# A change to a kernel

A Trainium2 kernel in raw Bass. Each change is traced through the code before it is run; then its result is given, and at the end why.

## The inputs

From the reference program:

~~~python
D_MODEL = 2048
BATCH = 1
SEQ = 256
DEPTH = 2
DEC_BATCH = 8
DEC_SEQ = 4
PAST_LEN = 2048
PAGE_SIZE = 128
N_MIXERS = 2
N_S5_LAYERS = (DEPTH + N_MIXERS - 1) // N_MIXERS
N_LRU_LAYERS = DEPTH // N_MIXERS
S5_GROUP = 16
S5_GROUPS = D_MODEL // S5_GROUP
S5_STATE = 64
S5_DT_MIN = 1e-3
S5_DT_MAX = 1e-1
D_RNN = D_MODEL
LRU_HEADS = 8
LRU_BLOCK = D_RNN // LRU_HEADS
CONV_WIDTH = 4
LRU_C = 8.0
LRU_MIN_RAD = 0.9
LRU_MAX_RAD = 0.999
PEER_HEADS = 8
N_KEYS = 128
N_EXPERTS = N_KEYS * N_KEYS
D_KEY = 256
D_HALF = D_KEY // 2
TOPK = 16
PEER_TOKEN_BLOCK = 128
RMS_EPS = 1e-6
kernel_name = "s5_rglru_peer_hybrid_step"
~~~

The reference program's inputs, by name, type and shape:

~~~text
x_prompt: float32 [1, 256, 2048]
x_sample: float32 [8, 4, 2048]
state_s5_re: float32 [1, 8, 128, 64]
state_s5_im: float32 [1, 8, 128, 64]
state_lru_h: float32 [1, 8, 2048]
state_lru_conv: float32 [1, 8, 3, 2048]
norm_mix: float32 [2, 2048]
norm_ffn: float32 [2, 2048]
norm_final: float32 [2048]
s5_lam_re: float32 [1, 128, 64]
s5_lam_im: float32 [1, 128, 64]
s5_log_dt: float32 [1, 128]
s5_b_re: float32 [1, 128, 64, 16]
s5_b_im: float32 [1, 128, 64, 16]
s5_c_re: float32 [1, 128, 16, 64]
s5_c_im: float32 [1, 128, 16, 64]
s5_d: float32 [1, 2048]
s5_w_glu: float32 [1, 2048, 2048]
s5_b_glu: float32 [1, 2048]
lru_w_in: float32 [1, 2048, 4096]
lru_conv_w: float32 [1, 4, 2048]
lru_conv_b: float32 [1, 2048]
lru_w_a: float32 [1, 8, 256, 256]
lru_b_a: float32 [1, 8, 256]
lru_w_i: float32 [1, 8, 256, 256]
lru_b_i: float32 [1, 8, 256]
lru_lam: float32 [1, 2048]
lru_w_out: float32 [1, 2048, 2048]
peer_w_q: float32 [2, 2048, 2048]
peer_sub_keys: float32 [2, 8, 2, 128, 128]
peer_u: float32 [2, 16384, 2048]
peer_v: float32 [2, 16384, 2048]
~~~

## The kernel

This version passes the check below. Parts that the changes do not touch are left out, as marked.

~~~python
from contextlib import ExitStack
import concourse.bass as bass
from concourse import mybir
F32 = mybir.dt.float32
I32 = mybir.dt.int32
U32 = mybir.dt.uint32
ALU = mybir.AluOpType
ACT = mybir.ActivationFunctionType
AX_X = mybir.AxisListType.X
P = 128
D = 2048
KT = D // P
SEQ = 256
SB, ST = 8, 4
NS = SB * ST
NT = SEQ + NS
TILES = 3
COPIES = P // NS
BANK = 512
GROUP = 4
PI = 3.14159265358979
TWO_PI_LOW = 6.283185
ROUND = 12582912.0
EPS = 1e-6
LOWEST = -3.0e38
# ... lines 26 to 36 stand in the diff
ROUNDS_OF = [PICKS // RING, PICKS // RING, PICKS // COPIES // RING]
ROUND_AT = [0, PICKS // RING, 2 * PICKS // RING]
ROUNDS = COLS // RING
V_D, V_BGLU, V_CW, V_CB, V_BA, V_BI, V_LAM, V_N = 0, 1, 2, 6, 7, 8, 9, 10
def token_cols(t):
    return slice(t * P, (t + 1) * P) if t < 2 else slice(SEQ, NT)
class Steps:
    def __init__(self):
        self.base, self.i, self.per, self.n = 0, 0, 0, 0
    def enter(self, i, per):
        self.base, self.i, self.per, self.n = self.base + self.n, i, per, 0
    def leave(self, rounds):
        assert self.n == self.per, (self.n, self.per)
        self.base, self.i, self.per, self.n = self.base + rounds * self.per, 0, 0, 0
# ... lines 51 to 57 stand in the diff
        def sb(name, shape, dt=F32):
            return ctx.enter_context(nc.sbuf_tensor(name, shape, dt))
        def sem(name):
            return ctx.enter_context(nc.semaphore(name))
        X = sb("X", [P, TILES, D])
        HN = sb("HN", [P, TILES, D])
        HT = sb("HT", [P, KT, NT])
        W = sb("W", [P, WRING, D])
        GB = sb("GB", [P, 2, D])
# ... lines 67 to 70 left out
        iota = sb("iota", [P, SEQ])
# ... lines 72 to 74 left out
        ps = ctx.enter_context(nc.psum_tensor("ps", [P, 8, BANK], F32))
        hn_flat = HN[:].rearrange("p a b -> p (a b)")
        def view(at, n, base=None):
            return (arena if base is None else base)[:, at:at + n]
        YT = view(0, KT * NT).rearrange("p (k n) -> p k n", k=KT)
        SSO = view(4608, 1024).rearrange("p (c q b) -> p c q b", c=2, q=S5_Q)
        S0 = view(5632, 1024).rearrange("p (c q b) -> p c q b", c=2, q=S5_Q)
        par = [view(6656 + 68 * n, 68) for n in range(24)]
        BC = view(8320, 1024).rearrange("p (h c n) -> p h c n", h=2, c=4)
        BX = view(9344, 256).rearrange("p (c n) -> p c n", c=2)
        BT = view(9600, 256).rearrange("p (c n) -> p c n", c=2)
# ... lines 86 to 88 left out
        BSF = view(10368, 512).rearrange("p (h c n) -> p h c n", h=2, c=2)
        SF = view(10880, 128).rearrange("p (c q) -> p c q", c=2)
        PT = view(11008, 512).rearrange("p (n m) -> p n m", n=4)
        UX = view(11520, QK * NT).rearrange("p (q n) -> p q n", q=QK)
# ... lines 93 to 97 left out
        PRY = hn_flat[:, 4096:5120].rearrange("p (q t) -> p q t", q=QK)
        vecs = view(21888, 192)
        SIG = view(17792, 4 * NT).rearrange("p (n m) -> p n m", n=4)
        OT0 = view(13056, KT * NT).rearrange("p (k n) -> p k n", k=KT)
        REP0 = view(18944, D)
        GT = view(0, KT * NT).rearrange("p (k n) -> p k n", k=KT)
        XC = view(4608, KT * NT).rearrange("p (k n) -> p k n", k=KT)
        XBP = view(9216, KT * (SEQ + 3)).rearrange("p (k n) -> p k n", k=KT)
        XBS = view(9216 + KT * (SEQ + 3), KT * SB * 7).rearrange("p (k b n) -> p k b n", k=KT, b=SB)
        TH = view(9216, KT * NT).rearrange("p (k n) -> p k n", k=KT)
        RA = view(14256, KT * NT).rearrange("p (k n) -> p k n", k=KT)
        IG = hn_flat[:, 0:KT * NT].rearrange("p (k n) -> p k n", k=KT)
        LIN = view(18864, 512)
        LCONV = view(18864, 384).rearrange("p (k b n) -> p k b n", k=KT, b=SB)
        LH0 = view(18864 + 384, 128).rearrange("p (k b) -> p k b", k=KT)
        LOUT = view(19376, 576)
        LT = view(19952, 128).rearrange("p (k b) -> p k b", k=KT)
        LS = [view(20080 + 16 * n, 16) for n in range(8)]
# ... lines 116 to 137 stand in the diff
        GG = view(20864, 384)
        AV = view(21248, 384)
        WG = view(21632, 384)
        A8 = view(22016, RING)
        x_in = [sem(f"x_in{t}") for t in range(TILES)]
        small_in = sem("small_in")
        s5_in = sem("s5_in")
        lru_in_sem = sem("lru_in_sem")
        gain_in = sem("gain_in")
        consts = sem("consts")
        slab_in = [sem(f"slab_in{r}") for r in range(WRING)]
        slab_done = sem("slab_done")
        bank_read = sem("bank_read")
        norm_sq, norm_v, norm_rt, norm_h = sem("norm_sq"), sem("norm_v"), sem("norm_rt"), sem("norm_h")
        norm_tp, norm_ht = sem("norm_tp"), sem("norm_ht")
        glu_out = sem("glu_out")
        mix_rep, mix_tp, mix_x = sem("mix_rep"), sem("mix_tp"), sem("mix_x")
        vstep, pstep, astep = sem("vstep"), sem("pstep"), sem("astep")
        s5_pa, s5_pv = sem("s5_pa"), sem("s5_pv")
        s5_b_in, s5_c_in = [sem("s5_b_in0"), sem("s5_b_in1")], [sem("s5_c_in0"), sem("s5_c_in1")]
        s5_bx, s5_bt, s5_btc, s5_ux = sem("s5_bx"), sem("s5_bt"), sem("s5_btc"), sem("s5_ux")
        s5_cn, s5_dd, s5_bu, s5_bur = sem("s5_cn"), sem("s5_dd"), sem("s5_bu"), sem("s5_bur")
        s5_bsc, s5_bsd, s5_prod, s5_f = sem("s5_bsc"), sem("s5_bsd"), sem("s5_prod"), sem("s5_f")
        s5_tab, s5_p, s5_y, s5_yg = sem("s5_tab"), sem("s5_p"), sem("s5_y"), sem("s5_yg")
        s5_sf, s5_zero, stores = sem("s5_sf"), sem("s5_zero"), sem("stores")
        y_stored, top_go, pool_go = sem("y_stored"), sem("top_go"), sem("pool_go")
        lru_pad, lru_xb, lru_xc, lru_st = sem("lru_pad"), sem("lru_xb"), sem("lru_xc"), sem("lru_st")
# ... lines 165 to 171 stand in the diff
        dots, act_g, peer_acc, peer_sum, peer_x = sem("dots"), sem("act_g"), sem("peer_acc"), sem("peer_sum"), sem("peer_x")
        block = ctx.enter_context(nc.Block())
        @block.sync
        def _(sp):
            for t in range(TILES):
                sp.dma_start(X[:, t, :], x[t]).then_inc(x_in[t], 16)
            def s5_bc_tile(i, h, first):
                k = 2 * i + h
                for part, slot_in, used in ((0, s5_b_in, s5_bx), (1, s5_c_in, s5_y)):
                    if not first:
                        sp.wait_ge(used, k - 1)
                    sp.dma_start(BC[:, h, 2 * part:2 * part + 2, :].rearrange("p c n -> p (c n)"),
                                 s5_bc[bass.ds(k, 1), :, 2 * P * part:2 * P * (part + 1)].rearrange("a p n -> p (a n)")
# ... lines 185 to 187 left out
            for r in range(WRING):
                sp.dma_start(W[:, r, :], slabs[r]).then_inc(slab_in[r], 16)
# ... lines 190 to 192 left out
            with sp.Fori(1, SLABS // WRING) as g:
                for r in range(WRING):
                    sp.wait_ge(slab_done, g * WRING + (r - WRING + 1))
                    sp.dma_start(W[:, r, :], slabs[bass.ds(g * WRING + r, 1)].rearrange("a p n -> p (a n)")).then_inc(slab_in[r], 16)
            for n in range(SLABS // WRING * WRING, SLABS):
                sp.wait_ge(slab_done, n - WRING + 1)
                sp.dma_start(W[:, n % WRING, :], slabs[n]).then_inc(slab_in[n % WRING], 16)
# ... lines 200 to 203 left out
            sp.dma_start(ys_out, HN[0:NS, 2, :]).then_inc(y_stored, 16)
            sp.wait_ge(y_stored, 16 * 3)
        @block.gpsimd
        def _(pool):
            st = Steps()
            for n in range(2):
                pool.dma_start(GB[:, n, :], norms[n:n + 1, :].partition_broadcast(P)).then_inc(gain_in, 16)
# ... lines 211 to 218 left out
            pool.wait_ge(pstep, st.next())
# ... lines 220 to 230 left out
            def discrete_b(i, h, first):
# ... lines 232 to 237 left out
                for n, (c, e) in enumerate([(0, 0), (1, 1), (0, 1), (1, 0)]):
                    ins = nc.gpsimd.tensor_tensor(t[n], b[c], f[e], ALU.mult)
# ... lines 240 to 246 left out
            def sample_states(i, h):
# ... lines 248 to 253 left out
                for step in range(ST):
                    for n, (c, e) in enumerate([(0, 0), (1, 1), (0, 1), (1, 0)]):
                        ins = nc.gpsimd.tensor_tensor(t[n], a[c], s[e], ALU.mult)
                    ins.then_inc(pstep, 1)
                    pool.wait_ge(pstep, st.next())
                    nc.gpsimd.tensor_tensor(t[0], t[0], t[1], ALU.subtract)
                    nc.gpsimd.tensor_tensor(t[2], t[2], t[3], ALU.add).then_inc(pstep, 1)
                    pool.wait_ge(pstep, st.next())
                    s = [BS[:, h, c, :, :, step] for c in range(2)]
                    nc.gpsimd.tensor_tensor(s[0], s[0], t[0], ALU.add)
                    ins = nc.gpsimd.tensor_tensor(s[1], s[1], t[2], ALU.add)
                    if step < ST - 1:
                        ins.then_inc(pstep, 1)
                        pool.wait_ge(pstep, st.next())
                        pool.sem_inc(pool_go, 1)
                ins.then_inc(s5_bsd, 1)
                pool.wait_ge(s5_bsd, k + 1)
                pool.sem_inc(pool_go, 1)
                for c in range(2):
                    ins = nc.gpsimd.tensor_copy(SSO[:, c, bass.ds(k * QK, QK), :], s[c])
                ins.then_inc(pstep, 1)
                pool.wait_ge(pstep, st.next())
            def s5_tile(i, h, first=False, last=False):
# ... lines 277 to 280 left out
                if not last:
                    if not first:
                        pool.wait_ge(s5_y, 2 * i + h)
                        pool.sem_inc(pool_go, 1)
# ... lines 285 to 292 left out
            with pool.Fori(1, KT // 2 - 1) as i:
                st.enter(i - 1, 2 * per_tile)
                s5_tile(i, 0)
                s5_tile(i, 1)
            st.leave(KT // 2 - 2)
            s5_tile(KT // 2 - 1, 0)
            s5_tile(KT // 2 - 1, 1, last=True)
            pool.dma_start(s5s_out, SSO[:].rearrange("p c q b -> p (c q b)")).then_inc(stores, 16)
# ... lines 301 to 307 stand in the diff
                    pool.dma_start(GB[:, n % 2, :], norms[n:n + 1, :].partition_broadcast(P)).then_inc(gain_in, 16)
                pool.wait_ge(picks_ready, layer + 1)
                for table, base in ((experts_u[layer], 2 * layer * ROUNDS), (experts_v[layer], (2 * layer + 1) * ROUNDS)):
                    with pool.Fori(0, ROUNDS) as i:
                        for r in range(RING):
                            pool.wait_ge(row_used, i * RING + (base * RING + r + 1))
                            nc.gpsimd.tensor_copy(ixs[:, r:r + 1], GI[:, bass.ds(i * RING + r, 1)]).then_inc(index_set, 1)
                            pool.wait_ge(index_set, i * RING + (base * RING + r + 1))
                            pool.sem_inc(gather_go, 1)
                            pool.indirect_dma_start(ring[:, r, :], None, table,
                                                    bass.IndirectOffsetOnAxis(ap=ixs[:, r:r + 1], axis=0)).then_inc(row_in[r], 16)
            gathers(0)
            pool.wait_ge(peer_x, 1)
            pool.dma_start(LIN, lru_in).then_inc(lru_in_sem, 16)
            nc.gpsimd.memset(XBP[:, :, 0:3], 0.0).then_inc(lru_pad, 1)
            pool.wait_ge(lru_in_sem, 16)
            nc.gpsimd.tensor_copy(XBS[:, :, :, 0:3], LCONV).then_inc(lru_pad, 1)
            pool.wait_ge(lru_hs, 1)
# ... lines 326 to 331 stand in the diff
            def norm_transposes(j):
                for t in range(TILES):
                    pe.wait_ge(norm_h, 3 * j + t + 1)
                    rows = P if t < 2 else NS
                    for g in range(GROUP):
# ... lines 337 to 339 left out
                        for e in range(4):
                            k = 4 * g + e
                            mm = nc.tensor.transpose(ps[:, 2 + n % 2, rows * e:rows * (e + 1)],
                                                     HN[0:rows, t, P * k:P * (k + 1)], ident[0:rows, 0:rows])
                        mm.then_inc(norm_tp, 1)
            def product(slab, n0, groups, rhs):
                with pe.Fori(0, groups) as g:
                    for r in range(GROUP):
                        slot = (slab + r) % WRING
                        pe.wait_ge(slab_in[slot], g * 16 + 16 * ((slab + r) // WRING + 1))
                        pe.wait_ge(bank_read, g * GROUP + (n0 + r + 1))
                        for k in range(KT):
                            mm = nc.tensor.matmul(ps[:, r % 2, 0:NT], W[:, slot, P * k:P * (k + 1)], rhs[:, k, :],
                                                  start=(k == 0), stop=(k == KT - 1))
                        mm.then_inc(slab_done, 1)
            def mixer_out(o, src, rep):
                for t in range(TILES):
                    if t == 2:
                        pe.wait_ge(mix_rep, o + 1)
                    for g in range(GROUP):
                        n = 12 * o + 4 * t + g
                        if n >= 2:
                            pe.wait_ge(mix_x, n - 1)
                        for e in range(4):
                            k = 4 * g + e
# ... lines 365 to 387 stand in the diff
                    mm = nc.tensor.matmul(ps[:, 4 + c, :], repsum[:], ACC[:, BANK * c:BANK * (c + 1)], start=True, stop=True)
                mm.then_inc(peer_sum, 1)
            pe.wait_ge(consts, 2)
            norm_transposes(0)
            def s5_in_part(i, h, first):
# ... lines 393 to 395 left out
                for c in range(2):
                    mm = nc.tensor.transpose(ps[:, 4, P * c:P * (c + 1)], BX[:, c, :], ident[:])
                mm.then_inc(s5_bt, 1)
# ... lines 399 to 402 left out
                for c in range(2):
                    for e in range(2):
                        nc.tensor.matmul(ps[:, 2 * c + e, :], BT[:, c, :], UX[:, 2 * e:2 * e + 2, 0:SEQ],
                                         start=True, stop=True)
                    mm = nc.tensor.matmul(ps[:, 6, P * c:P * (c + 1)], BT[:, c, :], UX[:, :, SEQ:NT],
                                          start=True, stop=True)
                mm.then_inc(s5_bu, 1)
            def s5_out_part(k, h):
# ... lines 411 to 419 left out
                for q in range(QK):
                    rows = slice(QC * q, QC * (q + 1))
                    cr, ci = BC[:, h, 2, rows], CN[:, h, rows]
                    for n, c in enumerate((cr, cr, ci, ci)):
                        nc.tensor.matmul(ps[rows, 5, 0:SEQ], c, PR[n][:, q, :], start=False, stop=(n == 3), skip_group_check=True)
                    for n, c in enumerate((cr, ci)):
                        mm = nc.tensor.matmul(ps[rows, 7, 0:NS], c, BSF[:, h, n, NS * q:NS * (q + 1)], start=False,
                                              stop=(n == 1), skip_group_check=True)
                mm.then_inc(s5_y, 1)
# ... lines 429 to 431 left out
            with pe.Fori(1, KT // 2) as i:
                for h in range(2):
                    s5_in_part(i, h, False)
                    s5_out_part(2 * i + (h - 1), 1 - h)
            s5_out_part(KT - 1, 1)
            pe.wait_ge(s5_yg, KT)
            product(SLAB_GLU, 0, 4, YT)
            pe.wait_ge(glu_out, GROUP + 16)
# ... lines 440 to 447 stand in the diff
            product(SLAB_XB, 32, 4, HT)
            pe.wait_ge(lru_xc, 1)
            pe.wait_ge(bank_read, 48 + 2)
            for s in range(4):
                slot = (SLAB_GATE + s) % WRING
                pe.wait_ge(slab_in[slot], 16 * ((SLAB_GATE + s) // WRING + 1))
                for b in range(8):
# ... lines 455 to 458 left out
                    for e in range(2):
                        at = P * (2 * b + e)
                        mm = nc.tensor.matmul(ps[:, n % 2, 0:NT], W[:, slot, at:at + P], XC[:, 2 * head + e, :],
                                              start=(e == 0), stop=(e == 1))
                    mm.then_inc(gate_mm, 1)
                pe.drain().then_inc(slab_done, 1)
            pe.wait_ge(gate_ev, 32)
            product(SLAB_IN, 48, 4, HT)
            pe.wait_ge(lru_y, 1)
            product(SLAB_OUT, 64, 4, GT)
            pe.wait_ge(bank_read, 80 + 2)
# ... lines 470 to 477 stand in the diff
            act.dma_start(CH[:].rearrange("p v k -> p (v k)"), chan).then_inc(small_in, 16)
            act.dma_start(vecs, s5_vec).then_inc(s5_in, 16)
            act.dma_start(S0[:].rearrange("p c q b -> p (c q b)"), s5_h0).then_inc(s5_in, 16)
            act.sem_inc(bank_read, 2)
            A = nc.scalar.activation
            ast = Steps()
            def norm_tile(j, t):
                layer = j // 2 - 1
# ... lines 486 to 489 left out
                elif t < 2:
                    act.wait_ge(row_used, RING * ((2 * layer + 1) * ROUNDS + ROUND_AT[t + 1]) + RING)
                else:
                    act.wait_ge(peer_x, layer + 1)
                A(HN[:, t, :], X[:, t, :], ACT.Square, accum_out=nrm[:, t:t + 1]).then_inc(norm_sq, 1)
                act.wait_ge(norm_v, 6 * j + 2 * t + 1)
                A(nrm[:, 6 + t:7 + t], nrm[:, 3 + t:4 + t], ACT.Sqrt).then_inc(norm_rt, 1)
            def norm_rows(j, t):
                w = P if t < 2 else NS
                for g in range(GROUP):
                    n = 12 * j + 4 * t + g
                    act.wait_ge(norm_tp, n + 1)
                    A(HT[:, 4 * g:4 * g + 4, token_cols(t)],
                      ps[:, 2 + n % 2, 0:4 * w].rearrange("p (k n) -> p k n", k=4), ACT.Copy).then_inc(norm_ht, 1)
# ... lines 504 to 514 left out
            def replicate(rep, src):
                return A(rep.rearrange("p (k r n) -> p k r n", k=KT, r=COPIES),
                         src[:, :, SEQ:NT].unsqueeze(2).to_broadcast([P, KT, COPIES, NS]), ACT.Copy)
            def out_rows(o, src, rep):
                replicate(rep, src).then_inc(mix_rep, 1)
# ... lines 520 to 526 left out
            A(dte, dt, ACT.Exp).then_inc(s5_pa, 1)
# ... lines 528 to 539 left out
            def turns(k1):
                for q in range(QK):
                    A(PRD[:, q, :], iota[:], ACT.Copy, scale=phi[:, bass.ds(k1 * QK + q, 1)])
                    ins = A(PRY[:, q, :], iota[:], ACT.Identity, scale=phi[:, bass.ds(k1 * QK + q, 1)], bias=cst[:, 1:2])
# ... lines 544 to 555 left out
            def spread_u(k):
                for q in range(QK):
                    rows = slice(QC * q, QC * (q + 1))
                    ins = A(UX[rows, q, :], HT[rows, bass.ds(k, 1), :].rearrange("p a n -> p (a n)"), ACT.Copy)
# ... lines 560 to 563 left out
            def s5_tile(i, h, first=False, last=False, reuse=True):
# ... lines 565 to 568 left out
                A(BT[:].rearrange("p c n -> p (c n)"), ps[:, 4, 0:2 * P], ACT.Copy).then_inc(s5_btc, 1)
# ... lines 570 to 576 left out
                A(BSF[:, h, :, :], ps[:, 6, 0:2 * P].rearrange("p (c n) -> p c n", c=2), ACT.Copy).then_inc(s5_bsc, 1)
# ... lines 578 to 598 left out
            ast.leave(KT // 2 - 2)
# ... lines 600 to 602 left out
            with act.Fori(0, 4) as g:
                for r in range(GROUP):
                    act.wait_ge(slab_done, g * GROUP + (SLAB_GLU + r + 1))
                    act.wait_ge(glu_out, g * GROUP + (r + 1))
                    A(SIG[:, r, :], ps[:, r % 2, 0:NT], ACT.Sigmoid,
                      bias=CH[:, V_BGLU, bass.ds(g * GROUP + r, 1)]).then_inc(bank_read, 1)
            act.wait_ge(glu_out, GROUP + 16)
            out_rows(0, OT0, REP0)
            norm(1)
            def evacuate(slab, groups, dst):
                with act.Fori(0, groups) as g:
                    for r in range(GROUP):
                        act.wait_ge(slab_done, g * GROUP + (slab + r + 1))
                        A(dst[:, bass.ds(g * GROUP + r, 1), :].rearrange("p a n -> p (a n)"), ps[:, r % 2, 0:NT],
# ... lines 617 to 632 stand in the diff
            norm(2)
            lam = CH[:, V_LAM, :]
            A(LS[0], lam, ACT.Abs).then_inc(lru_sp, 1)
            act.wait_ge(lru_sp, 1)
            A(LS[1], LS[0], ACT.Exp, scale=-1.0).then_inc(lru_sp, 1)
            act.wait_ge(lru_sp, 3)
            A(LS[3], LS[2], ACT.Ln).then_inc(lru_sp, 1)
            act.wait_ge(lru_pad, 2)
            with act.Fori(0, 4) as g:
                for r in range(GROUP):
                    act.wait_ge(slab_done, g * GROUP + (SLAB_XB + r + 1))
                    A(XBP[:, bass.ds(g * GROUP + r, 1), 3:].rearrange("p a n -> p (a n)"), ps[:, r % 2, 0:SEQ], ACT.Copy)
                    A(XBS[:, bass.ds(g * GROUP + r, 1), :, 3:].rearrange("p a b n -> p (a b) n"),
                      ps[:, r % 2, SEQ:NT].rearrange("p (b n) -> p b n", b=SB), ACT.Copy).then_inc(bank_read, 1)
# ... lines 647 to 657 left out
            for k in range(KT):
                ins = A(TH[:, k, :], RA[:, k, :], ACT.Tanh, scale=LS[5][:, k:k + 1])
            ins.then_inc(lru_th, 1)
            def gate_columns(first):
                with act.Fori(first, first + 2) as g:
                    for r in range(GROUP):
                        act.wait_ge(slab_done, g * GROUP + (SLAB_IN + r + 1))
                        A(GT[:, bass.ds(g * GROUP + r, 1), :].rearrange("p a n -> p (a n)"), ps[:, r % 2, 0:NT],
                          ACT.Gelu).then_inc(bank_read, 1)
            for k in range(KT):
                ins = A(RA[:, k, :], RA[:, k, :], ACT.Exp, scale=LS[6][:, k:k + 1])
            ins.then_inc(lru_a, 1)
            gate_columns(0)
            act.wait_ge(lru_v, 1)
            A(TH, TH, ACT.Sqrt).then_inc(lru_rt, 1)
            gate_columns(2)
            evacuate(SLAB_OUT, 4, OT1)
            act.wait_ge(bank_read, 82)
            out_rows(1, OT1, REP1)
            norm(3)
            peer(1)
            for t in range(TILES):
                norm_tile(4, t)
        @block.vector
        def _(dve):
# ... lines 683 to 688 stand in the diff
                dve.wait_ge(vstep, st.next())
            def settle_all(ins):
                settle(ins)
                dve.sem_inc(top_go, 1)
            def norm_tile(j, t):
                dve.wait_ge(norm_sq, 3 * j + t + 1)
                V.tensor_scalar(nrm[:, 3 + t:4 + t], nrm[:, t:t + 1], 1.0 / D, EPS, ALU.mult, ALU.add).then_inc(norm_v, 1)
                dve.wait_ge(norm_rt, 3 * j + t + 1)
                V.reciprocal(nrm[:, 9 + t:10 + t], nrm[:, 6 + t:7 + t]).then_inc(norm_v, 1)
# ... lines 698 to 702 left out
            def add_mixer(o, t):
                for g in range(GROUP):
# ... lines 705 to 707 left out
                    V.tensor_tensor(X[:, t, cols], ps[:, 4 + n % 2, :], X[:, t, cols], ALU.add).then_inc(mix_x, 1)
# ... lines 709 to 732 left out
            V.tensor_tensor(phi[:, 0:64], trn, t1, ALU.subtract).then_inc(s5_pv, 1)
# ... lines 734 to 756 left out
            def fractions(k1):
                dve.wait_ge(s5_prod, k1 + 1)
                V.scalar_tensor_tensor(PRD, PRY, ROUND, PRD, ALU.subtract, ALU.subtract).then_inc(s5_f, 1)
            def s5_tile(i, h, first=False, last=False):
# ... lines 761 to 775 left out
                for src, dst in ((M[0], M[1]), (M[2], M[3])):
                    for q in range(QK):
                        ins = V.tensor_tensor_scan(dst[:, q, :], dec[:, bass.ds(k * QK + q, 1)].to_broadcast([P, SEQ]),
# ... lines 779 to 789 left out
                V.tensor_tensor(SF[:, 1, bass.ds(k * QK, QK)], end[2], end[3], ALU.add)
# ... lines 791 to 794 left out
            with dve.Fori(1, KT // 2 - 1) as i:
                st.enter(i - 1, 4)
                s5_tile(i, 0)
                s5_tile(i, 1)
            st.leave(KT // 2 - 2)
# ... lines 800 to 802 left out
            dve.wait_ge(s5_y, KT)
            with dve.Fori(0, 4) as g:
                for r in range(GROUP):
                    dve.wait_ge(bank_read, g * GROUP + (r + 3))
                    n = g * GROUP + r
# ... lines 808 to 872 stand in the diff
                    ins = V.tensor_copy(GI[rows, 2 * PICKS:COLS], GI[rows, src])
                ins.then_inc(picks_ready, 1)
                dve.wait_ge(picks_ready, layer + 1)
                settle(V.memset(ACC, 0.0))
                base = 2 * layer * ROUNDS
                for t in range(TILES):
                    with dve.Fori(0, ROUNDS_OF[t]) as i:
                        first = base + ROUND_AT[t]
                        for r in range(RING):
                            dve.wait_ge(row_in[r], i * 16 + 16 * (first + 1))
                            V.tensor_tensor_reduce(ring[:, r, :], ring[:, r, :], HN[:, t, :], 1.0, 0.0, ALU.mult, ALU.add,
                                                   A8[:, r:r + 1]).then_inc(row_used, 1)
                        dve.wait_ge(row_used, i * RING + (RING * (first + 1) + RING))
                        st.enter(i, 1)
                        settle(V.tensor_copy(AV[:, bass.ds(i * RING + ROUND_AT[t] * RING, RING)], A8))
                    st.leave(ROUNDS_OF[t])
                dve.sem_inc(dots, 1)
                dve.wait_ge(act_g, layer + 1)
                settle(V.tensor_tensor(WG[:, 0:COLS], WG[:, 0:COLS], GG[:, 0:COLS], ALU.mult))
                base += ROUNDS
                for t in range(TILES):
                    to = X[:, t, :] if t < 2 else ACC
                    with dve.Fori(0, ROUNDS_OF[t]) as i:
                        first = base + ROUND_AT[t]
                        for r in range(RING):
                            dve.wait_ge(row_in[r], i * 16 + 16 * (first + 1))
                            dve.wait_ge(row_used, i * RING + (RING * first + RING + r))
                            V.scalar_tensor_tensor(to, ring[:, r, :], WG[:, bass.ds(i * RING + (ROUND_AT[t] * RING + r), 1)],
                                                   to, ALU.mult, ALU.add).then_inc(row_used, 1)
# ... lines 902 to 905 left out
                dve.sem_inc(peer_acc, 1)
                dve.wait_ge(peer_sum, layer + 1)
                V.tensor_tensor(X[:, 2, :], ps[:, 4:8, :].rearrange("p b n -> p (b n)"), X[:, 2, :], ALU.add).then_inc(peer_x, 1)
                dve.wait_ge(peer_x, layer + 1)
# ... lines 910 to 913 left out
            V.tensor_scalar(LS[2], LS[1], 1.0, None, ALU.add).then_inc(lru_sp, 1)
# ... lines 915 to 943 left out
            dve.sem_inc(lru_xc, 1)
# ... lines 945 to 947 left out
            for half in range(2):
# ... lines 949 to 951 left out
                ins = V.scalar_tensor_tensor(th, th, 2.0, LV, ALU.mult, ALU.mult)
                if half == 0:
                    settle(ins)
            ins.then_inc(lru_v, 1)
# ... lines 956 to 967 left out
            for n in range(ST):
                settle(V.tensor_tensor(LT, ra_s[:, :, :, n], prev, ALU.mult))
                settle(V.tensor_tensor(hs_s[:, :, :, n], bx_s[:, :, :, n], LT, ALU.add))
                prev = hs_s[:, :, :, n]
            V.tensor_copy(LOUT[:, 0:16], XC[:, :, SEQ - 1])
            V.tensor_copy(LOUT[:, 64:192].rearrange("p (k b) -> p k b", k=KT), prev).then_inc(lru_hs, 1)
            dve.wait_ge(bank_read, 64 + 2)
            dve.wait_ge(lru_hs, 1)
            V.tensor_tensor(GT, GT, XC, ALU.mult).then_inc(lru_y, 1)
            dve.wait_ge(bank_read, 82)
            add_and_norm(1)
            peer(1)
def kernel(**inputs):
    import numpy as np
    import concourse.bacc as _bacc
    from concourse import mybir as _mybir
    from concourse.bass_utils import run_bass_kernel_spmd as _run
    a = {k: np.asarray(v) for k, v in inputs.items()}
    def column_slabs(w):
# ... lines 987 to 998 stand in the diff
        a["s5_d"][0], a["s5_b_glu"][0], *a["lru_conv_w"][0], a["lru_conv_b"][0],
        a["lru_b_a"][0].reshape(-1), a["lru_b_i"][0].reshape(-1), a["lru_lam"][0])], axis=1)
    def states(v):
        return v.reshape(S5_Q, 2, 64, *v.shape[2:]).transpose(1, 2, 0, *range(3, v.ndim + 1)).reshape(P, S5_Q, *v.shape[2:])
    log_dt = np.repeat(a["s5_log_dt"][0][:, None], 64, axis=1)
    s5_vec = np.concatenate([states(a["s5_lam_re"][0]), states(a["s5_lam_im"][0]), states(log_dt)], axis=1)
    def by_group(v):
        out = np.zeros((2, 64, S5_Q, 2, 16), v.dtype)
        w = v.reshape(2, 64, S5_Q, 16)
        out[0, :, :, 0], out[1, :, :, 1] = w[0], w[1]
        return out.reshape(P, KT, P)
    bc = [by_group(states(v)) for v in (a["s5_b_re"][0], a["s5_b_im"][0], a["s5_c_re"][0].transpose(0, 2, 1),
                                        a["s5_c_im"][0].transpose(0, 2, 1))]
    s5_bc = np.stack(bc, axis=2).transpose(1, 0, 2, 3).reshape(KT, P, 4 * P)
    s5_h0 = np.concatenate([states(v[0].transpose(1, 2, 0)).reshape(P, -1) for v in (a["state_s5_re"], a["state_s5_im"])], axis=1)
    conv = a["state_lru_conv"][0].reshape(SB, 3, KT, P).transpose(3, 2, 0, 1).reshape(P, -1)
    h0 = a["state_lru_h"][0].reshape(SB, KT, P).transpose(2, 1, 0).reshape(P, -1)
    sample = a["x_sample"].reshape(NS, D)
# ... lines 1017 to 1023 stand in the diff
    outs = {"y": (2, P, D), "ys": (NS, D), "s5p": (P, 2 * S5_Q), "s5s": (P, 2 * S5_Q * SB), "lru": (P, 576)}
    nc = _bacc.Bacc("TRN2", target_bir_lowering=False, num_devices=1)
    args, in_map = [], {}
    for name, v in arrays.items():
        v = np.ascontiguousarray(v)
# ... lines 1029 to 1032 left out
    hybrid_step(nc, *args)
    r = _run(nc, [in_map], core_ids=[0]).results[0]
    y, ys, s5p, s5s, lru = (np.asarray(r[f"out_{name}_dram"]) for name in outs)
    def groups(v):
        return v.reshape(2, 64, S5_Q, -1).transpose(3, 2, 0, 1).reshape(-1, 2 * S5_Q, 64)
    s5p = s5p.reshape(P, 2, S5_Q)
    s5s = s5s.reshape(P, 2, S5_Q, SB)
    hp, cp, hs, cs = lru[:, 0:16], lru[:, 16:64], lru[:, 64:192], lru[:, 192:576]
    return (y.reshape(1, SEQ, D), ys.reshape(SB, ST, D),
# ... lines 1042 to 1045 left out
~~~

## The check

Each version is built for the chip and then run in the instruction-level simulator with its race detector on. The run must end, and the outputs must be finite and agree with the reference within bounds. A version can fail by a data race, a semaphore race, a deadlock, NaN or inf, wrong values, a read of memory that it has not written, or a refusal by the build. The simulator fills memory that was never written with NaN and refuses most reads of bytes that still belong to an earlier tile. The race detector takes semaphore waits and drains, with what follows from them, as order. Queue order serves between TensorE's matmuls and transposes, except in the row-tile case below; on another engine it does not order a compute instruction's write after an earlier compute instruction's read, whatever the distance. It also counts as data races, when nothing orders them, two engines on one PSUM bank and 32-partition quadrant, reads included; two matmuls from different row tiles of one tiling mode into one bank and quadrant; and two Pool instructions in which different Q7 cores both read or both write the same 16 partitions, the cores being counted from each operand's start partition. A wait on an engine's compute instruction covers its earlier compute instructions. Most reads of SBUF or PSUM bytes last written under another tensor's name are refused, padding included.

## Change 1, to the kernel above

~~~diff
--- before.py
+++ after.py
@@ -26,11 +26,10 @@
 S5_Q = 64
 QK = 4
 QC = 32
-SLAB_GLU, SLAB_Q0, SLAB_KEY0, SLAB_XB, SLAB_GATE = 0, 16, 32, 33, 49
-SLAB_IN, SLAB_OUT, SLAB_Q1, SLAB_KEY1, SLABS = 53, 69, 85, 101, 102
+SLAB_GLU, SLAB_Q0, SLAB_XB, SLAB_GATE, SLAB_IN, SLAB_OUT, SLAB_Q1, SLABS = 0, 16, 32, 48, 52, 68, 84, 100
 WRING = 4
 HEADS, TOPK, NKEYS = 8, 16, 128
-LISTS = 2 * HEADS
+CANDS = TOPK * TOPK
 PICKS = HEADS * TOPK
 RING = 8
 COLS = 2 * PICKS + PICKS // COPIES
@@ -51,7 +50,7 @@
     def next(self):
         self.n += 1
         return self.i * self.per + (self.base + self.n)
-def hybrid_step(nc, x, norms, slabs, chan, s5_vec, s5_bc, s5_h0, lru_in, u0, v0, u1, v1,
+def hybrid_step(nc, x, norms, slabs, keys, chan, s5_vec, s5_bc, s5_h0, lru_in, u0, v0, u1, v1,
                 y_out, ys_out, s5p_out, s5s_out, lru_out):
     experts_u, experts_v = [u0, u1], [v0, v1]
     with ExitStack() as ctx:
@@ -116,22 +115,19 @@
         LV = view(20208, KT // 2 * NT).rearrange("p (k n) -> p k n", k=KT // 2)
         OT1 = XC
         REP1 = view(14256, D)
-        QT = view(0, KT * NT).rearrange("p (k n) -> p k n", k=KT)
-        REPQ = view(4608, D)
-        SC = view(6656, D)
-        SCW = view(8704, D)
-        OH = view(10752, D)
-        TV = view(12800, 256)
-        TI = view(13056, 256).bitcast(U32)
-        TF = view(13312, 256)
-        BV = view(13568, 128)
-        BP = view(13696, 128).bitcast(U32)
-        AB = view(13824, 256).bitcast(U32)
-        ABF = view(14080, 256)
-        II = view(14336, 256)
-        GE = view(14592, 128)
-        GE2 = view(14720, 128)
-        GS = view(14848, 16)
+        KEYS = view(0, D)
+        QT = view(2048, 4 * NT).rearrange("p (h s n) -> p h s n", h=2, s=2)
+        REPQ = view(3200, 4 * P).rearrange("p (h s n) -> p h s n", h=2, s=2)
+        at = 5632
+        small = {}
+        for name, n in (("TV", 6 * TOPK), ("TI", 6 * TOPK), ("TF", 6 * TOPK), ("C", TILES * CANDS), ("LEFT", TILES * CANDS),
+                        ("BV", 3 * TOPK), ("BP", 3 * TOPK), ("AB", 6 * TOPK), ("ABF", 6 * TOPK), ("OH", 2 * TILES * CANDS),
+                        ("II", 6 * TOPK), ("GE", TILES * PICKS), ("GS", 6 * HEADS)):
+            small[name] = view(at, n)
+            at += n
+        TV, TI, TF, C, LEFT = (small[n] for n in ("TV", "TI", "TF", "C", "LEFT"))
+        BV, BP, AB, ABF, OH, II, GE, GS = (small[n] for n in ("BV", "BP", "AB", "ABF", "OH", "II", "GE", "GS"))
+        TI, BP, AB = (w.bitcast(U32) for w in (TI, BP, AB))
         ring = view(0, RING * D).rearrange("p (r d) -> p r d", r=RING)
         ACC = view(18432, D)
         GI = view(20480, 384).bitcast(I32)
@@ -165,7 +161,7 @@
         gate_mm, gate_ev, lru_sp, lru_a = sem("gate_mm"), sem("gate_ev"), sem("lru_sp"), sem("lru_a")
         lru_th, lru_v, lru_rt, lru_y = sem("lru_th"), sem("lru_v"), sem("lru_rt"), sem("lru_y")
         lru_hs = sem("lru_hs")
-        key_rep, key_mm, key_sc, tile_top = sem("key_rep"), sem("key_mm"), sem("key_sc"), sem("tile_top")
+        keys_in, key_q, key_mm, key_used = sem("keys_in"), sem("key_q"), sem("key_mm"), sem("key_used")
         soft_in, soft_exp, picks_ready = sem("soft_in"), sem("soft_exp"), sem("picks_ready")
         row_in = [sem(f"row_in{r}") for r in range(RING)]
         row_used, index_set, gather_go = sem("row_used"), sem("index_set"), sem("gather_go")
@@ -301,7 +297,9 @@
             pool.wait_ge(s5_sf, 1)
             pool.dma_start(s5p_out, SF[:].rearrange("p c q -> p (c q)")).then_inc(stores, 16)
             pool.wait_ge(stores, 32)
+            pool.wait_ge(glu_out, GROUP + 16)
             pool.sem_inc(s5_zero, 1)
+            pool.dma_start(KEYS, keys[0]).then_inc(keys_in, 16)
             def gathers(layer):
                 for n in ((2, 3) if layer == 0 else (4,)):
                     pool.wait_ge(norm_h, 3 * (n - 1))
@@ -326,6 +324,8 @@
             pool.dma_start(lru_out, LOUT).then_inc(stores, 16)
             pool.wait_ge(stores, 48)
             pool.sem_inc(s5_zero, 1)
+            pool.wait_ge(slab_done, SLAB_OUT + 16)
+            pool.dma_start(KEYS, keys[1]).then_inc(keys_in, 16)
             gathers(1)
         @block.tensor
         def _(pe):
@@ -365,23 +365,37 @@
                             part = src[:, k, t * P:(t + 1) * P] if t < 2 else rep[:, P * k:P * (k + 1)]
                             mm = nc.tensor.transpose(ps[:, 4 + n % 2, P * e:P * (e + 1)], part, ident[:])
                         mm.then_inc(mix_tp, 1)
-            def scores(layer):
-                slab = (SLAB_KEY0, SLAB_KEY1)[layer]
-                slot = slab % WRING
-                pe.wait_ge(slab_in[slot], 16 * (slab // WRING + 1))
-                pe.wait_ge(bank_read, (16 if layer == 0 else 80) + 16 + 2)
-                for t in range(TILES):
-                    if t == 2:
-                        pe.wait_ge(key_rep, layer + 1)
-                    if t > 0:
-                        pe.wait_ge(key_sc, 3 * layer + t)
-                    for j in range(LISTS):
-                        q = QT[:, j, t * P:(t + 1) * P] if t < 2 else REPQ[:, P * j:P * (j + 1)]
-                        mm = nc.tensor.matmul(ps[:, 4 + j // 4, P * (j % 4):P * (j % 4 + 1)], q,
-                                              W[:, slot, P * j:P * (j + 1)], start=True, stop=True)
+            def queries(slab, n0, layer):
+                def scores(h, par):
+                    pe.wait_ge(key_q, h * 2 + (16 * layer + 2))
+                    pe.wait_ge(key_used, h + (8 * layer + 1))
+                    for t in range(TILES):
+                        for e in range(2):
+                            q = QT[:, par, e, t * P:(t + 1) * P] if t < 2 else REPQ[:, par, e, :]
+                            at = 256 * (t % 2) + P * e
+                            mm = nc.tensor.matmul(ps[:, 4 + 2 * par + t // 2, at:at + P], q,
+                                                  KEYS[:, bass.ds(h * 256 + P * e, P)], start=True, stop=True)
                     mm.then_inc(key_mm, 1)
-                pe.wait_ge(key_sc, 3 * layer + 3)
-                pe.sem_inc(slab_done, 1)
+                def slab_product(g, r):
+                    slot = (slab + r) % WRING
+                    pe.wait_ge(slab_in[slot], g * 16 + 16 * ((slab + r) // WRING + 1))
+                    pe.wait_ge(bank_read, g * GROUP + (n0 + r + 1))
+                    for k in range(KT):
+                        mm = nc.tensor.matmul(ps[:, r % 2, 0:NT], W[:, slot, P * k:P * (k + 1)], HT[:, k, :],
+                                              start=(k == 0), stop=(k == KT - 1))
+                    mm.then_inc(slab_done, 1)
+                pe.wait_ge(keys_in, 16 * (layer + 1))
+                for r in range(GROUP):
+                    slab_product(0, r)
+                scores(0, 0)
+                with pe.Fori(1, 4) as g:
+                    slab_product(g, 0)
+                    slab_product(g, 1)
+                    scores(g * 2 - 1, 1)
+                    slab_product(g, 2)
+                    slab_product(g, 3)
+                    scores(g * 2, 0)
+                scores(HEADS - 1, 1)
             def sample_sum(layer):
                 pe.wait_ge(peer_acc, layer + 1)
                 for c in range(4):
@@ -440,8 +454,7 @@
             mixer_out(0, OT0, REP0)
             norm_transposes(1)
             pe.wait_ge(norm_ht, 24)
-            product(SLAB_Q0, 16, 4, HT)
-            scores(0)
+            queries(SLAB_Q0, 16, 0)
             sample_sum(0)
             norm_transposes(2)
             pe.wait_ge(norm_ht, 36)
@@ -470,8 +483,7 @@
             mixer_out(1, OT1, REP1)
             norm_transposes(3)
             pe.wait_ge(norm_ht, 48)
-            product(SLAB_Q1, 80, 4, HT)
-            scores(1)
+            queries(SLAB_Q1, 80, 1)
             sample_sum(1)
         @block.scalar
         def _(act):
@@ -617,16 +629,17 @@
                           ACT.Copy).then_inc(bank_read, 1)
             def peer(layer):
                 act.wait_ge(s5_zero, layer + 1)
-                evacuate((SLAB_Q0, SLAB_Q1)[layer], 4, QT)
-                act.wait_ge(bank_read, (34, 98)[layer])
-                replicate(REPQ, QT).then_inc(key_rep, 1)
-                for t in range(TILES):
-                    act.wait_ge(key_mm, 3 * layer + t + 1)
-                    if t > 0:
-                        act.wait_ge(tile_top, 3 * layer + t)
-                    A(SC, ps[:, 4:8, :].rearrange("p b n -> p (b n)"), ACT.Copy).then_inc(key_sc, 1)
-                    act.wait_ge(soft_in, 3 * layer + t + 1)
-                    A(GE2, GE, ACT.Exp).then_inc(soft_exp, 1)
+                slab = (SLAB_Q0, SLAB_Q1)[layer]
+                with act.Fori(0, 4) as g:
+                    for r in range(GROUP):
+                        act.wait_ge(slab_done, g * GROUP + (slab + r + 1))
+                        par, e = r // 2, r % 2
+                        A(QT[:, par, e, :], ps[:, r % 2, 0:NT], ACT.Copy)
+                        A(REPQ[:, par, e, :].rearrange("p (r n) -> p r n", r=COPIES),
+                          ps[:, r % 2, SEQ:NT].unsqueeze(1).to_broadcast([P, COPIES, NS]), ACT.Copy).then_inc(key_q, 1)
+                        act.sem_inc(bank_read, 1)
+                act.wait_ge(soft_in, layer + 1)
+                A(GE, GE, ACT.Exp).then_inc(soft_exp, 1)
                 act.wait_ge(dots, layer + 1)
                 A(WG[:, 0:COLS], AV[:, 0:COLS], ACT.Gelu).then_inc(act_g, 1)
             peer(0)
@@ -683,6 +696,7 @@
             V = nc.vector
             st = Steps()
             dve.sem_inc(row_used, RING)
+            dve.sem_inc(key_used, 2)
             dve.sem_inc(glu_out, GROUP)
             def settle(ins):
                 ins.then_inc(vstep, 1)
@@ -808,65 +822,75 @@
                     V.tensor_tensor(OT0[:, bass.ds(n, 1), :].rearrange("p a n -> p (a n)"), SIG[:, r, :],
                                     YT[:, bass.ds(n, 1), :].rearrange("p a n -> p (a n)"), ALU.mult).then_inc(glu_out, 1)
             add_and_norm(0)
-            def lists(ap, n, w):
-                return [ap[:, w * j:w * (j + 1)] for j in range(n)]
-            def top16(values, work, best, index, n, w):
-                vs, ws, bs, ix = lists(values, n, w), lists(work, n, w), lists(best, n, TOPK), lists(index, n, TOPK)
+            def top16(values, best, index, n, w):
+                bs = [best[:, TOPK * j:TOPK * (j + 1)] for j in range(n)]
+                ix = [index[:, TOPK * j:TOPK * (j + 1)] for j in range(n)]
+                left = [LEFT[:, w * j:w * (j + 1)] for j in range(n)]
                 for j in range(n):
-                    ins = V.max(bs[j][:, 0:8], vs[j])
+                    ins = V.max(bs[j][:, 0:8], values[j])
                 settle_all(ins)
                 for j in range(n):
-                    V.max_index(ix[j][:, 0:8], bs[j][:, 0:8], vs[j])
-                    ins = V.match_replace(ws[j], bs[j][:, 0:8], vs[j], LOWEST)
+                    V.max_index(ix[j][:, 0:8], bs[j][:, 0:8], values[j])
+                    ins = V.match_replace(left[j], bs[j][:, 0:8], values[j], LOWEST)
                 settle_all(ins)
                 for j in range(n):
-                    ins = V.max(bs[j][:, 8:16], ws[j])
+                    ins = V.max(bs[j][:, 8:16], left[j])
                 settle_all(ins)
                 for j in range(n):
-                    ins = V.max_index(ix[j][:, 8:16], bs[j][:, 8:16], ws[j])
+                    ins = V.max_index(ix[j][:, 8:16], bs[j][:, 8:16], left[j])
                 settle_all(ins)
-            tv4 = TV.rearrange("p (h s k) -> p h s k", h=HEADS, s=2)
-            tf4 = TF.rearrange("p (h s k) -> p h s k", h=HEADS, s=2)
-            cube = [P, HEADS, TOPK, TOPK]
+            tv4 = TV.rearrange("p (t s k) -> p t s k", t=TILES, s=2)
+            tf4 = TF.rearrange("p (t s k) -> p t s k", t=TILES, s=2)
+            ge4 = GE.rearrange("p (t h k) -> p t h k", t=TILES, h=HEADS)
+            gi4 = GI.rearrange("p (t h k) -> p t h k", t=TILES, h=HEADS)
+            cube = [P, TILES, TOPK, TOPK]
             def as_cube(ap):
-                return ap.rearrange("p (h a b) -> p h a b", h=HEADS, a=TOPK)
-            def choose(layer, t):
-                dve.wait_ge(key_sc, t + (3 * layer + 1))
+                return ap.rearrange("p (t a b) -> p t a b", t=TILES, a=TOPK)
+            def choose(layer, h, par):
+                dve.wait_ge(key_mm, h + (HEADS * layer + 1))
                 dve.sem_inc(top_go, 1)
-                top16(SC, SCW, TV, TI, LISTS, NKEYS)
+                top16([ps[:, 4 + 2 * par + t // 2, 256 * (t % 2) + P * e:256 * (t % 2) + P * (e + 1)]
+                       for t in range(TILES) for e in range(2)], TV, TI, 2 * TILES, NKEYS)
+                dve.sem_inc(key_used, 1)
                 V.tensor_copy(TF, TI)
-                settle_all(V.tensor_tensor(as_cube(SC), tv4[:, :, 0, :].unsqueeze(3).to_broadcast(cube),
-                                       tv4[:, :, 1, :].unsqueeze(2).to_broadcast(cube), ALU.add))
-                top16(SC, SCW, BV, BP, HEADS, TOPK * TOPK)
-                bv = BV.rearrange("p (h k) -> p h k", h=HEADS)
-                V.tensor_scalar(AB[:, 0:PICKS], BP, 4, None, ALU.logical_shift_right)
-                V.tensor_scalar(AB[:, PICKS:], BP, 15, None, ALU.bitwise_and)
-                V.tensor_tensor(GE.rearrange("p (h k) -> p h k", h=HEADS), bv,
-                                bv[:, :, 0:1].to_broadcast([P, HEADS, TOPK]), ALU.subtract).then_inc(soft_in, 1)
-                dve.wait_ge(soft_in, t + (3 * layer + 1))
+                settle_all(V.tensor_tensor(as_cube(C), tv4[:, :, 0, :].unsqueeze(3).to_broadcast(cube),
+                                           tv4[:, :, 1, :].unsqueeze(2).to_broadcast(cube), ALU.add))
+                top16([C[:, CANDS * t:CANDS * (t + 1)] for t in range(TILES)], BV, BP, TILES, CANDS)
+                bv = BV.rearrange("p (t k) -> p t k", t=TILES)
+                V.tensor_scalar(AB[:, 0:3 * TOPK], BP, 4, None, ALU.logical_shift_right)
+                V.tensor_scalar(AB[:, 3 * TOPK:], BP, 15, None, ALU.bitwise_and)
+                settle(V.tensor_tensor(ge4[:, :, bass.ds(h, 1), :].rearrange("p t a k -> p t (a k)"), bv,
+                                       bv[:, :, 0:1].to_broadcast([P, TILES, TOPK]), ALU.subtract))
                 settle(V.tensor_copy(ABF, AB))
+                oh = [OH[:, TILES * CANDS * s:TILES * CANDS * (s + 1)] for s in range(2)]
                 for s in range(2):
-                    part = ABF[:, PICKS * s:PICKS * (s + 1)].rearrange("p (h k) -> p h k", h=HEADS)
-                    settle(V.tensor_tensor(as_cube(OH), part.unsqueeze(3).to_broadcast(cube),
-                                           iota[:, 0:TOPK].unsqueeze(1).unsqueeze(1).to_broadcast(cube), ALU.is_equal))
-                    settle(V.tensor_tensor(as_cube(OH), as_cube(OH),
-                                           tf4[:, :, s, :].unsqueeze(2).to_broadcast(cube), ALU.mult))
-                    settle(V.tensor_reduce(II[:, PICKS * s:PICKS * (s + 1)], as_cube(OH).rearrange("p h a b -> p (h a) b"),
-                                           AX_X, ALU.add))
-                V.scalar_tensor_tensor(GI[:, bass.ds(t * PICKS, PICKS)], II[:, 0:PICKS], float(NKEYS), II[:, PICKS:],
-                                       ALU.mult, ALU.add)
-                dve.wait_ge(soft_exp, t + (3 * layer + 1))
-                ge = GE2.rearrange("p (h k) -> p h k", h=HEADS)
-                settle(V.tensor_reduce(GS[:, 0:HEADS], ge, AX_X, ALU.add))
-                settle(V.reciprocal(GS[:, HEADS:], GS[:, 0:HEADS]))
-                V.tensor_tensor(GG[:, bass.ds(t * PICKS, PICKS)].rearrange("p (h k) -> p h k", h=HEADS), ge,
-                                GS[:, HEADS:].unsqueeze(2).to_broadcast([P, HEADS, TOPK]), ALU.mult).then_inc(tile_top, 1)
+                    part = ABF[:, 3 * TOPK * s:3 * TOPK * (s + 1)]
+                    ins = V.tensor_tensor(oh[s].rearrange("p (a b) -> p a b", b=TOPK),
+                                          part.unsqueeze(2).to_broadcast([P, 3 * TOPK, TOPK]),
+                                          iota[:, 0:TOPK].unsqueeze(1).to_broadcast([P, 3 * TOPK, TOPK]), ALU.is_equal)
+                settle(ins)
+                for s in range(2):
+                    ins = V.tensor_tensor(as_cube(oh[s]), as_cube(oh[s]), tf4[:, :, s, :].unsqueeze(2).to_broadcast(cube), ALU.mult)
+                settle(ins)
+                settle(V.tensor_reduce(II, OH.rearrange("p (a b) -> p a b", b=TOPK), AX_X, ALU.add))
+                ii = II.rearrange("p (s t k) -> p s t k", s=2, t=TILES)
+                V.scalar_tensor_tensor(gi4[:, :, bass.ds(h, 1), :].rearrange("p t a k -> p t (a k)"), ii[:, 0], float(NKEYS),
+                                       ii[:, 1], ALU.mult, ALU.add)
             def peer(layer):
-                with dve.Fori(0, TILES) as t:
-                    st.enter(t, 18)
-                    choose(layer, t)
-                st.leave(TILES)
-                dve.wait_ge(tile_top, 3 * layer + 3)
+                dve.wait_ge(key_q, 16 * layer + 1)
+                with dve.Fori(0, HEADS // 2) as i:
+                    st.enter(i, 2 * 14)
+                    choose(layer, i * 2, 0)
+                    choose(layer, i * 2 + 1, 1)
+                st.leave(HEADS // 2)
+                dve.sem_inc(soft_in, 1)
+                dve.wait_ge(soft_exp, layer + 1)
+                ge = GE.rearrange("p (g k) -> p g k", k=TOPK)
+                groups = TILES * HEADS
+                settle(V.tensor_reduce(GS[:, 0:groups], ge, AX_X, ALU.add))
+                settle(V.reciprocal(GS[:, groups:], GS[:, 0:groups]))
+                settle(V.tensor_tensor(GG.rearrange("p (g k) -> p g k", k=TOPK), ge,
+                                       GS[:, groups:].unsqueeze(2).to_broadcast([P, groups, TOPK]), ALU.mult))
                 for c in range(1, COPIES):
                     rows, src = slice(NS * c, NS * (c + 1)), slice(2 * PICKS + NS * c, 2 * PICKS + NS * (c + 1))
                     V.tensor_copy(GG[rows, 2 * PICKS:COLS], GG[rows, src])
@@ -987,12 +1011,12 @@
         n = w.shape[1] // P
         return w.reshape(KT, P, n, P).transpose(2, 1, 0, 3).reshape(n, P, D)
     gates = np.stack([a["lru_w_a"][0], a["lru_w_i"][0]]).reshape(2, 4, 2, 2, P, 2, P)
-    keys = a["peer_sub_keys"].reshape(2, LISTS, NKEYS, P).transpose(0, 3, 1, 2).reshape(2, P, D)
+    keys = a["peer_sub_keys"].reshape(2, 2 * HEADS, NKEYS, P).transpose(0, 3, 1, 2).reshape(2, P, D)
     slabs = np.concatenate([
-        column_slabs(a["s5_w_glu"][0]), column_slabs(a["peer_w_q"][0]), keys[0:1],
+        column_slabs(a["s5_w_glu"][0]), column_slabs(a["peer_w_q"][0]),
         column_slabs(a["lru_w_in"][0][:, D:]), gates.transpose(1, 4, 2, 0, 5, 3, 6).reshape(4, P, D),
         column_slabs(a["lru_w_in"][0][:, :D]), column_slabs(a["lru_w_out"][0]),
-        column_slabs(a["peer_w_q"][1]), keys[1:2]])
+        column_slabs(a["peer_w_q"][1])])
     def channels(v):
         return v.reshape(KT, P).T
     chan = np.concatenate([channels(v) for v in (
@@ -1017,7 +1041,7 @@
     arrays = {
         "x": np.concatenate([a["x_prompt"].reshape(2, P, D), np.tile(sample, (COPIES, 1))[None]]),
         "norms": np.stack([a["norm_mix"][0], a["norm_ffn"][0], a["norm_mix"][1], a["norm_ffn"][1], a["norm_final"]]),
-        "slabs": slabs, "chan": chan, "s5_vec": s5_vec, "s5_bc": s5_bc, "s5_h0": s5_h0,
+        "slabs": slabs, "keys": keys, "chan": chan, "s5_vec": s5_vec, "s5_bc": s5_bc, "s5_h0": s5_h0,
         "lru_in": np.concatenate([conv, h0], axis=1),
         "u0": a["peer_u"][0], "v0": a["peer_v"][0], "u1": a["peer_u"][1], "v1": a["peer_v"][1],
     }
~~~

### Trace

1. The hunks in order.
- Constants: key slabs leave `slabs`, which becomes 100 long with new starts; `CANDS` is 256.
- Views: `KEYS` 0..2048, `QT` 2048..3200, `REPQ` 3200..3712, small views from 5632.
- Semaphores: `keys_in, key_q, key_mm, key_used` replace `key_rep, key_mm, key_sc, tile_top`.
- Pool: two `KEYS` loads, behind `glu_out` and `slab_done`.
- TensorE: `queries` interleaves slab products (banks 0, 1) with `scores` (banks 4 to 7).
- ScalarE: evacuation into `QT` and `REPQ`, then `key_q` and `act.sem_inc(bank_read, 1)`; one Exp in place on `GE`.
- VectorE: `key_used` starts at 2; `choose` runs per head over three tiles; one softmax at the end.
- Host: `keys` is a separate array.

2. Slab numbering. GLU 0..15, Q0 16..31, XB 32..47, gates 48..51, IN 52..67, OUT 68..83, Q1 84..99. The host concatenates in that order, 100 in all. The removed `pe.sem_inc(slab_done, 1)` belonged to the removed key slabs, so `slab_done` still equals slabs consumed. Since 100 is a multiple of 4, the tail loop in sync is empty.

3. Extents. The small views total 96·3 + 768·2 + 48·2 + 96·2 + 1536 + 96 + 384 + 48 = 4176 columns, ending at 9808. `GS` has 48 columns, and the softmax uses 24 and 24. `OH` as 96 groups of 16 fits `II` at 96. These fit in the ring's range, and arena size does not grow.

4. Who still uses those bytes in layer 0? `KEYS` and `QT` overlay `YT` (0..4608). Pool waits `glu_out` for 20, which requires all 16 OT0 multiplies, hence all GLU products. ScalarE writes `QT` only after `s5_zero`, raised behind that wait. The small views overlay `S0` and the S5 parameters; VectorE writes them after `key_mm`, which follows `keys_in`, which follows Pool's S5 work. `SSO` ends at 5632 and its store is waited. Ordered.

5. Layer 1. `KEYS` overlays `GT`; Pool waits `slab_done >= 84`, the end of OUT. The small views overlay `OT1`, but VectorE starts choosing after `key_mm`, issued after `mixer_out(1)` and the normalisation. Later gathers wait `picks_ready`, after the last score use. Closed.

6. Score indexing. Slab 4g+r is list 2h+e with h = 2g+par, par = r//2, e = r%2; `KEYS` column h·256+128e is that list. For g=1: products r=0,1, then `scores(1, 1)`, then r=2,3, then `scores(2, 0)`. The last is `scores(7, 1)`. Waits are `key_q >= 2` for h=0, 8 for h=3 and 16 for h=7. Correct.

7. Can ScalarE overwrite `QT` par 0 while TensorE still reads it? The write for (g=1, r=0) waits for that product's `slab_done`, and `scores(0, 0)` precedes that product on TensorE, whose matmuls complete in program order. Par 1 is the same with `scores(2g-1, 1)` before (g, 2). Closed.

8. Score banks. Par 0 uses banks 4, 5; par 1 uses 6, 7. `key_used` begins at 2: h=0 needs 1, h=1 needs 2, h=2 needs 3, hence the first choice's reads finished. In layer 1 h=0 needs 9, the reads of h=6 in layer 0. The increment follows a settled wait on VectorE. No conflict there.

9. Step counts in `choose`: 4 in the first `top16`, 1 for `C`, 4 in the second, then GE, ABF, OH compare, OH multiply, and II: 14. `st.enter(i, 2 * 14)` matches. The unsettled `GI` write is covered by the next settled instruction, or by the softmax's settles.

10. Banks 0 and 1. The old path used `evacuate`, whose Copy carried `.then_inc(bank_read, 1)`. The new loop issues:
`A(QT[:, par, e, :], ps[:, r % 2, 0:NT], ACT.Copy)`
then the `REPQ` activation with `.then_inc(key_q, 1)`, then `act.sem_inc(bank_read, 1)`.
No `act.wait_ge(key_q, ...)` stands between the reads and the increment. What does that increment certify? The Trainium skill's PSUM page says a sequencer-only instruction waits only for earlier ones to be dispatched, so its increment can fire while the engine instruction is still in flight; completion needs the increment on the producer, or a drain. Here neither is used.

11. First trips in layer 0. After GLU `bank_read` stands at 18. Products (0,0) and (0,1) need 17 and 18 and fill banks 0 and 1. ScalarE sees `slab_done >= 17`, dispatches its two reads of bank 0, and the sequencer raises `bank_read` to 19. Product (0,2) waits `bank_read >= 19`, then writes bank 0, columns 0..287, all partitions. Does anything else order it after the reads? Its other wait is `slab_in`, a DMA. The `key_q` wait lies in `scores(0, 0)`, after product (0,3). So the ScalarE reads of bank 0 and the TensorE write of bank 0 have no ordering between them. Product (0,3) on bank 1, needing 20, is in the same state.

12. Middle trip: product (1,0) on bank 0 follows `scores(0, 0)`, whose `key_q >= 2` covers only the reads for r=0,1; the latest bank 0 read is r=2, its third `key_q`. So it too is open. For (2,0), the latest covering wait is `scores(2, 0)` with `key_q >= 6`, while the last bank 0 read is the seventh. The gap persists through the loop and in layer 1.

13. Two other sequencer increments printed here, `dve.sem_inc(key_used, 1)` and `dve.sem_inc(soft_in, 1)`, follow a wait that covers the data. The `bank_read` increment in ScalarE's `peer` is without such a wait.

14. Weighing. Counts balance, so no deadlock appears; layouts and indices agree, so the values would be right if timing were kind. The certain fault on every schedule is the missing completion order between ScalarE's reads of banks 0 and 1 and the product two slabs later, starting at (0,2) of layer 0. The forecast is a data race report on that PSUM bank.

Verdict before the run: it fails with a data race (chance of passing: 6 in 100).

### Result

The version failed with a data race.

~~~text
PsumBankConflict: PSUM bank conflict (core 0): PE WRITE(ps) and the earlier Activation READ(ps) both use PSUM bank 0, partitions 0-31, and nothing orders them: the earlier instruction is Activation instruction #392 and engine PE is only synchronized with Activation instructions through #390.
Prior Instruction I-3394 : ACT Activation out=[dt.float32@arena_set+3200:[[22528, 128], [1, 128]]] in=[dt.float32@ps_set+256:[[4096, 128], [0, 4], [1, 32]], 0, 1, 0] func=ActivationFunctionType.Copy  update:S[key_q]++1
Current Instruction I-1866 :  PE Matmult wait:S[bank_read]>=19 out=[dt.float32@ps_set:[[4096, 128], [1, 288]]] in=[dt.float32@HT_set:[[4608, 128], [1, 288]], dt.float32@W_set+4096:[[8192, 128], [1, 128]]] start_tensor_calc=True stop_tensor_calc=False tile_size=(128, 128) tile_position=(0, 0) 
~~~

## Trying a fix

Steps 10 and 11 found this: I-1866 is product (0,2) waiting `bank_read` >= 19, and I-3394 is the first `REPQ` read of bank 0, updating `key_q`. A repair must make ScalarE wait for that `key_q` increment before raising `bank_read`; TensorE still needs both counts.

~~~diff
--- before.py
+++ after.py
@@ -638,4 +638,5 @@
                         A(REPQ[:, par, e, :].rearrange("p (r n) -> p r n", r=COPIES),
                           ps[:, r % 2, SEQ:NT].unsqueeze(1).to_broadcast([P, COPIES, NS]), ACT.Copy).then_inc(key_q, 1)
+                        act.wait_ge(key_q, g * GROUP + (16 * layer + r + 1))
                         act.sem_inc(bank_read, 1)
                 act.wait_ge(soft_in, layer + 1)
~~~

Each `bank_read` increment now follows completion of both reads, in both layers. The waited count is 16 per layer plus 4g+r+1, exactly what ScalarE has issued by then, so the wait depends on nothing from TensorE and adds no deadlock. Totals are unchanged. The remaining risk is a second fault, in the arena overlays or the per-head choice on VectorE, that the early stop hid; the settled steps and score bank counts look sound. Chance of passing: 85 in 100.

The patched version passed the check.

The run confirms that `act.wait_ge(key_q, ...)` before `act.sem_inc(bank_read, 1)` cures the fault in the simulator; the patched version was not run on a chip. ScalarE gives up starting the next slab's evacuation before the `REPQ` read completes. The cause's "A repair must" and "TensorE still needs both counts" are too strong: a drain, or one completion count on the `REPQ` activation that `scores` also waits for, would serve. No other printed place needs mending.

## Why change 1 failed

The PSUM page of the Trainium skill states the rule: a sequencer instruction, a semaphore op included, waits only until earlier instructions are dispatched. An increment on the producing instruction, or on a drain, marks completion. The starting kernel's `evacuate` put the `bank_read` increment on its Copy.

The fault can also matter on a chip: the PSUM page says two engines on one bank and quadrant at once raise `PSUM_COLLISION` and give colliding readers mostly wrong data. Whether the two accesses overlap in this kernel on a chip was not tested.

The trace in hindsight. Steps 10 and 11 decided it.

Recounted and holding: 4176 columns ending at 9808; 14 steps in `choose`; `key_q` waits 2, 8 and 16; `key_used` 9 for layer 1; and in step 12 the third and seventh reads against waits of 2 and 6.

The failing run settles bank 0 at (0,2). The later trips, bank 1 and layer 1 in steps 11 and 12 follow from the same line but were not reached by that run. The patched version's pass supports the closings in steps 4 to 9 in the simulator. The trace named no second fault, and none showed.

To carry over. When one evacuation's completion increment is split into two semaphores, check that each is attached to the last engine instruction that reads, to a later compute instruction of that engine or to a drain, or follows a drain or a wait on such an increment. A `sem_inc` after the read with no such wait or drain before it does not show that a PSUM bank is free.
